# A change to a kernel

A Trainium2 kernel in Tile. Each change is traced through the code before it is run; then its result is given, and at the end why.

## The inputs

From the reference program:

~~~python
D_MODEL = 1024
BATCH = 1
SEQ = 1024
DEPTH = 2
N_MIXERS = 2
N_LRU = (DEPTH + 1) // 2
N_FOX = DEPTH // 2
D_RNN = D_MODEL
LRU_BLOCKS = 16
LRU_BLOCK_DIM = D_RNN // LRU_BLOCKS
CONV_WIDTH = 4
LRU_C = 8.0
N_HEADS = 16
HEAD_DIM = D_MODEL // N_HEADS
Q_BLOCK = 128
D_FF = 4 * D_MODEL
EPS = 1e-6
NEG_INF = -1e30
kernel_name = "hawk_fox_interleaved_trunk"
_drawn_inputs = setup_inputs
def setup_inputs(seed: int = 0) -> dict:
    key = jax.random.key(seed)
    ks = jax.random.split(key, 20)
    f32 = jnp.float32
    nrm = lambda k, shape, fan_in: jax.random.normal(k, shape, f32) * (fan_in ** -0.5)
    a0 = jax.random.uniform(ks[12], (N_LRU, D_RNN), f32, minval=0.9, maxval=0.999)
    return {
        "x": jax.random.normal(ks[0], (BATCH, SEQ, D_MODEL), f32),
        "mix_norm": 1.0 + 0.02 * jax.random.normal(ks[1], (DEPTH, D_MODEL), f32),
        "mlp_norm": 1.0 + 0.02 * jax.random.normal(ks[2], (DEPTH, D_MODEL), f32),
        "mlp_w1": nrm(ks[3], (DEPTH, D_MODEL, D_FF), D_MODEL),
        "mlp_w2": nrm(ks[4], (DEPTH, D_FF, D_MODEL), D_FF),
        "lru_w_in": nrm(ks[5], (N_LRU, D_MODEL, 2 * D_RNN), D_MODEL),
        "lru_conv_w": nrm(ks[6], (N_LRU, CONV_WIDTH, D_RNN), CONV_WIDTH),
        "lru_conv_b": 0.02 * jax.random.normal(ks[7], (N_LRU, D_RNN), f32),
        "lru_w_r": nrm(ks[8], (N_LRU, LRU_BLOCKS, LRU_BLOCK_DIM, LRU_BLOCK_DIM), LRU_BLOCK_DIM),
        "lru_b_r": 0.1 * jax.random.normal(ks[9], (N_LRU, LRU_BLOCKS, LRU_BLOCK_DIM), f32),
        "lru_w_i": nrm(ks[10], (N_LRU, LRU_BLOCKS, LRU_BLOCK_DIM, LRU_BLOCK_DIM), LRU_BLOCK_DIM),
        "lru_b_i": 0.1 * jax.random.normal(ks[11], (N_LRU, LRU_BLOCKS, LRU_BLOCK_DIM), f32),
        "lru_lambda": jnp.log(a0) - jnp.log1p(-a0),
        "lru_w_out": nrm(ks[13], (N_LRU, D_RNN, D_MODEL), D_RNN),
        "fox_w_in": nrm(ks[14], (N_FOX, D_MODEL, 3 * D_MODEL + N_HEADS), D_MODEL),
        "fox_b_f": jax.random.uniform(ks[15], (N_FOX, N_HEADS), f32, minval=1.0, maxval=6.0),
        "fox_q_gain": 1.0 + 0.02 * jax.random.normal(ks[16], (N_FOX, HEAD_DIM), f32),
        "fox_k_gain": 1.0 + 0.02 * jax.random.normal(ks[17], (N_FOX, HEAD_DIM), f32),
        "fox_w_out": nrm(ks[18], (N_FOX, D_MODEL, D_MODEL), D_MODEL),
    }
def setup_inputs(seed=0):
    import zlib
    import numpy as np
    out = dict(_drawn_inputs(seed))
    spreads = {}
    factors = {'mix_norm': 4.195,
     'lru_b_r': 5.683,
     'lru_b_i': 3.745,
     'fox_q_gain': 8.0,
     'fox_k_gain': 8.0,
     'mlp_norm': 3.873}
    for name, (base, spread) in spreads.items():
        noise = np.random.default_rng([zlib.crc32(name.encode()), seed]).standard_normal(out[name].shape)
        drawn = base * np.exp(spread * noise) if base else spread * noise
        out[name] = __import__('jax').numpy.asarray(drawn.astype(out[name].dtype))
    for name, factor in factors.items():
        out[name] = (out[name] * factor).astype(out[name].dtype)
    return out
~~~

## The kernel

This version passes the check below. Parts that the changes do not touch are left out, as marked.

~~~python
# ... lines 1 to 4 stand in the diff
from concourse.masks import make_identity
from concourse._compat import with_exitstack
F32 = mybir.dt.float32
F32R = mybir.dt.float32r
AF = mybir.ActivationFunctionType
ALU = mybir.AluOpType
PSUM = bass.MemoryType.PSUM
DRAM = bass.MemoryType.DRAM
P = 128
# ... lines 14 to 17 left out
def tile_trunk(
    ctx: ExitStack,
# ... lines 20 to 34 left out
    fox_w_in: bass.AP,
# ... lines 36 to 40 left out
):
    nc = tc.nc
    S = x.shape[1]
    D = x.shape[2]
    FF = mlp_w1.shape[2]
    NH = fox_b_f.shape[1]
    HD = D // NH
    HPT = P // HD
    KT = D // P
    TT = S // P
    H = S // 2
    HB = H // P
    NCH = FF // D
    HALVES = (slice(0, H), slice(H, S))
    const = ctx.enter_context(tc.tile_pool(name="const", bufs=1))
    dram = ctx.enter_context(tc.tile_pool(name="dram", bufs=1, space=DRAM))
    def scope(name, side=None):
        return tc.tile_pool(name=name, bufs=1, side=side, reuse_waits="tile")
    now = {}
    psum = ctx.enter_context(tc.tile_pool(name="psum", bufs=1, space=PSUM))
    BANKS = {"pj": (0, 1), "sc": (2, 3), "tp": (4, 5), "mn": (6,), "pv": (7,),
             "out": (0, 1, 2, 3, 6, 7, 4, 5)}
    taken = {}
    def bank(tag):
        if isinstance(tag, str):
# ... lines 66 to 75 stand in the diff
    ones_h = const.tile([P, P], F32R, name="ones_h")
    pcol = const.tile([P, 2 * P], F32, name="pcol")
    sp8 = const.tile([P, 2, KT], F32, name="sp8")
    eps = const.tile([P, 1], F32, name="eps")
    nc.gpsimd.memset(eps, EPS)
    rho = const.tile([P, S], F32, name="rho")
    unit = const.tile([P, 1], F32, name="unit")
    nc.gpsimd.memset(unit, 1.0)
# ... lines 84 to 109 stand in the diff
    def pair_tiles(pool, tag):
        return [
            (
                pool.tile([P, S], F32R, tag=f"{tag}h{k}", name=f"{tag}h{k}"),
                pool.tile([P, S], F32R, tag=f"{tag}l{k}", name=f"{tag}l{k}"),
            )
            for k in range(KT)
        ]
    def gain_split(dst, src, g, sl):
        xh, xl = dst
        nc.scalar.activation(xh[:, sl], src, AF.Identity, scale=g)
        nc.vector.scalar_tensor_tensor(
            xl[:, sl], src, g, xh[:, sl].bitcast(F32), ALU.mult, ALU.subtract
        )
    def sumsq_add(ssq, src, first, hf, tmp):
        acc = ssq[:, HALVES[hf]]
        if first:
            nc.scalar.activation(acc, src, AF.Square)
        else:
            sq = tmp("sq")
            nc.scalar.activation(sq, src, AF.Square)
            nc.gpsimd.tensor_tensor(acc, acc, sq, ALU.add)
    def rsqrt(dst, v, bias, tmp, table):
        t = tmp("rs")
        with tc.issue_after(table):
            nc.scalar.activation(t, v, AF.Ln, bias=bias)
            nc.scalar.activation(dst, t, AF.Exp, scale=-0.5)
        t = tmp("rs")
        nc.scalar.activation(t, dst, AF.Square)
        nc.vector.scalar_tensor_tensor(t, v, bias, t, ALU.add, ALU.mult)
        nc.vector.tensor_scalar(t, t, -0.5, 1.5, ALU.mult, ALU.add)
        nc.vector.tensor_tensor(dst, dst, t, ALU.mult)
    def ln_exp_table():
        return tc.keep_in_program_order(
            nc.scalar.preload_act_table_set("natural_log_exp_and_others")
        )
    def mean_bcast(sq, ones, tmp, tag="mn"):
# ... lines 147 to 159 stand in the diff
            tag = share.get(name, name)
            return pool.tile([P, H], dt, tag=tag, name=f"t_{name}", bufs=bufs.get(tag, 1))
        return tmp
# ... lines 163 to 170 stand in the diff
        tmp = temps(st, sq=2)
        xt = []
        def load_x(hf):
            for t in range(hf * HB, (hf + 1) * HB):
                xt.append(st.tile([P, D], F32, name=f"xt{t}"))
                nc.sync.dma_start(xt[t], x[0, t * P:(t + 1) * P, :])
        prows = []
        for i in range(2):
            prows.append(st.tile([P, P], F32, name=f"prow{i}"))
            nc.vector.memset(prows[i], 0.0)
        n_rows = [0, 0]
        def rows(i, name, *aps):
            cols[name] = i * P + n_rows[i]
            c0 = 0
            for ap in aps:
                n, w = ap.shape
                nc.scalar.dma_start(prows[i][n_rows[i]:n_rows[i] + n, c0:c0 + w], ap)
                c0 += w
            n_rows[i] += n
        def to_columns(i):
            ps = bank("mn")
# ... lines 192 to 199 left out
        first_w = [load_w(lru_w_in[0], 0, c0) for c0 in (D, 0)]
        load_x(1)
        rows(1, "mlp", mlp_norm.rearrange("l (k p) -> (l k) p", p=P))
# ... lines 203 to 210 left out
        nc.vector.memset(cst[:, 0, :], 1.0 / D)
        nc.vector.memset(cst[:, 1, :], 0.0)
        for j in range(HPT):
            hs_ = slice(j * HD, (j + 1) * HD)
            nc.vector.memset(cst[hs_, 1, hs_], 1.0 / HD)
        nc.vector.tensor_copy(ones_d, cst[:, 0, :])
        nc.vector.tensor_copy(ones_h, cst[:, 1, :])
        def lru_rates():
            lam = pcol[:, cols["lam"]:cols["lam"] + KT]
            s1 = st.tile([P, KT], F32, name="s1")
            s2 = st.tile([P, KT], F32, name="s2")
            s3 = st.tile([P, KT], F32, name="s3")
            s4 = st.tile([P, KT], F32, name="s4")
            nc.vector.scalar_tensor_tensor(s1, lam, -1.0, lam, ALU.mult, ALU.min)
            nc.scalar.activation(s1, s1, AF.Sigmoid)
            nc.vector.tensor_scalar(s2, s1, -1.0, 2.0, ALU.mult, ALU.add)
            nc.vector.reciprocal(s2, s2)
            nc.vector.tensor_tensor(s2, s2, s1, ALU.mult)
            nc.vector.tensor_tensor(s3, s2, s2, ALU.mult)
            n_terms = 10
            nc.vector.memset(s4, 2.0 / (2 * n_terms - 1))
            for j in range(n_terms - 2, -1, -1):
                nc.vector.tensor_tensor(s4, s4, s3, ALU.mult)
                nc.vector.tensor_scalar(s4, s4, 1.0, 2.0 / (2 * j + 1), ALU.mult, ALU.add)
            nc.vector.tensor_tensor(s4, s4, s2, ALU.mult)
            nc.vector.tensor_scalar(s1, lam, -1.0, 0.0, ALU.mult, ALU.max)
            nc.vector.tensor_tensor(s4, s4, s1, ALU.add)
            nc.vector.tensor_scalar(sp8[:, 0, :], s4, 8.0, None, ALU.mult)
            nc.vector.tensor_scalar(sp8[:, 1, :], s4, -8.0, None, ALU.mult)
        ssq = st.tile([P, S], F32, name="ssq")
        for hf in range(2):
            sl = HALVES[hf]
            xk = []
            for k in range(KT):
                ps = bank(("tp", "sc", "pv", "tp", "sc")[k % 5])
# ... lines 246 to 250 left out
                gain_split(acts[k], ps, col("mix", k), sl)
                xk.append(st.tile([P, H], F32, tag="xk", name="xk", bufs=2 * KT))
                nc.vector.tensor_copy(xk[k], ps)
                sumsq_add(ssq, xk[k], k == 0, hf, tmp)
                nc.sync.dma_start(x_sp[k][:, sl], xk[k])
            norm_rho(ssq, hf, tmp)
            if hf == 0:
                to_columns(1)
                lru_rates()
        for v, r0 in ((1.0, 0), (-1.0, 4)):
            rows_v = st.tile([NH, 2, S], F32, tag="pm", name="pm", bufs=2)
            nc.gpsimd.memset(rows_v, v)
# ... lines 263 to 283 stand in the diff
            nc.vector.tensor_tensor(t, a, b, ALU.subtract)
            return t
        yield "p1", x11
        yield "p2", x21
        t1 = made(x12, x11)
        yield "p5", t1
        t2 = made(x22, t1)
        yield "p6", t2
        yield "p7", made(x22, x12)
        yield "p3", x22
        yield "p4", made(x21, t2)
    def strassen(nd, load, right, evict, sp, n_s, behind=None):
# ... lines 296 to 310 stand in the diff
                return s2
            if p in ("p5", "p7"):
                return kept[u][0 if p == "p5" else 2]
            if p == "p3":
                a12 = raw(12, u)
                nc.vector.tensor_tensor(a12, a12, kept[u][1], ALU.subtract)
                return a12
            return raw({"p1": 11, "p2": 12, "p4": 22}[p], u)
        def new_banks(n):
            n_sets = 8 // nd
            s = (sets[0] + min(n, n_sets - 1)) % n_sets
            return [bank(s * nd + q) for q in range(nd)]
        banks = {}
        for p in PRODUCTS:
            if p in ("p1", "p2", "p5"):
                banks[p] = new_banks(("p1", "p2", "p5").index(p))
            else:
                banks[p] = banks["p5" if p == "p3" else "p1"]
            fresh = p in ("p1", "p2", "p5")
            for u in range(nu):
                src = left(p, u)
                w = weight_unit(src)
                for ii in range(ni):
                    i = u * ni + ii
                    x = right(p, i)
                    for q in range(nd):
                        c = (ii * nd + q) * P
                        wh, wl = w[:, 0, c:c + P], w[:, 1, c:c + P]
                        ps = banks[p][q]
                        go = dict(skip_group_check=not fresh)
                        nc.tensor.matmul(ps, wh, x[:, 0], start=fresh and i == 0, stop=False, **go)
                        nc.tensor.matmul(ps, wl, x[:, 0], start=False, stop=False, **go)
                        nc.tensor.matmul(ps, wh, x[:, 1], start=False, stop=i == NP - 1, **go)
# ... lines 344 to 347 left out
        sets[0] += min(3, 8 // nd - 1)
    def mixer_out(name, w2d, ys, g0, close):
        tu = ops_st.enter_context(scope(f"tu_{name}"))
        units = {
            p: [
                tu.tile([P, 2, H], F32R, name=f"u{p}{i}") if i < NP - 1 or p == "p1" else None
                for i in range(NP)
# ... lines 355 to 357 left out
        ssq = rho
        order = [i + a * NP for i in range(NP) for a in range(2)]
        ND = 3
        with scope(f"tp_{name}") as tp:
            tmp = temps(tp)
            xs, begun, last = {}, {}, None
            def prepare(i):
                for (a, hf), xd in xs.items():
                    nc.scalar.activation(
                        xd, xd, AF.Identity, scale=col("mlp", g0 + i + a * NP)
                    )
                new = lambda: tp.tile([P, H], F32, tag="t", name="t", bufs=3)
# ... lines 370 to 396 stand in the diff
                if n >= ND:
                    begin(d)
                a, i = divmod(d, NP)
                for hf in range(2):
# ... lines 401 to 407 stand in the diff
                    xs[a, hf] = xd
                if n % 2:
                    if i == NP - 1:
                        close()
                        last = ops_st.enter_context(scope(f"tv_{name}", "right"))
# ... lines 413 to 419 stand in the diff
            def norm():
                for hf in range(2):
                    norm_rho(rho, hf, lambda n, dt=F32: hp.tile(
                        [P, H], dt, tag="t", name=f"t_{n}", bufs=6), hf)
            for g in range(FF // (4 * P)):
                held, h = {}, {}
                def load(blk, u):
                    nh, kh = blk // 10 - 1, blk % 10 - 1
                    r, c = (kh * NP + 2 * u) * P, (4 * g + 2 * nh) * P
                    return w1[r:r + 2 * P, c:c + 2 * P].rearrange("(i p) n -> p i n", p=P)
                def store(p, q, t):
                    nc.sync.dma_start(hid[2 * g + q][PRODUCTS.index(p)], t)
                def hidden(key, q, c, hf):
                    t = hp.tile([P, H], F32, tag="h", name="h", bufs=8)
                    nc.vector.scalar_tensor_tensor(
                        t, c, 0.0, rho[:, HALVES[hf]], ALU.max, ALU.mult
# ... lines 436 to 438 left out
                def evict(p, q, ps):
                    if p in ("p1", "p6", "p5"):
                        held[p, q] = t = hp.tile([P, H], F32, tag="cp", name="cp", bufs=6)
                        nc.scalar.copy(t, ps)
# ... lines 443 to 445 left out
                    else:
                        t = held[{"p2": "p1", "p7": "p5", "p3": "p6"}[p], q]
                        nc.vector.tensor_tensor(t, ps, t, ALU.add)
                        hidden({"p2": 11, "p7": 22, "p3": 12}[p], q, t, p != "p2")
                    if p == "p4":
                        new = lambda: hp.tile([P, H], F32, tag="t", name="t", bufs=6)
                        for o, src in operand_sums(new, *(h[k, q] for k in (11, 12, 21, 22))):
                            store(o, q, src)
                strassen(2, load, lambda p, i: units[p][i], evict, sp, 2, None if g else norm)
        ops_st.close()
        between()
        with scope(f"t{layer}") as tp, scope(f"x{layer}") as xp, scope(f"q{layer}") as sp2:
            xs = [xp.tile([P, S], F32, name=f"x{d}") for d in range(KT)]
            sets[0] = 0
# ... lines 460 to 466 stand in the diff
                    j = NP * ch + u
                    r = (4 * (j // 2) + 2 * kh + j % 2) * P
                    return w2[r:r + P, nh * H:(nh + 1) * H].rearrange("(i p) n -> p i n", p=P)
# ... lines 470 to 476 stand in the diff
                    for n, hf, done in {
                        "p1": ((0, 0, False),), "p2": ((0, 0, True),), "p6": ((0, 1, False),),
                        "p5": ((1, 1, False),), "p7": ((1, 1, True),), "p3": ((0, 1, True),),
                        "p4": ((1, 0, True),),
                    }[p]:
                        d = q + n * NP
                        xd = xs[d][:, HALVES[hf]]
# ... lines 484 to 491 stand in the diff
        with scope("lru") as lp:
            def tmp(name, dt=F32):
                return lp.tile([P, S], dt, tag=name, name=f"l_{name}", bufs=1 + (name == "g"))
            graws = []
            for i in range(2):
                graws.append(lp.tile([P, 2, P], F32, name=f"graw{i}"))
                nc.gpsimd.memset(graws[i], 0.0)
            def gates(c, xc, xch, xcl, g, gh, gl):
                rg, ig = (tmp(bias) for bias in ("br", "bi"))
                for gi, (gt, bias) in enumerate(((rg, "br"), (ig, "bi"))):
                    for sl in HALVES:
                        ps = bank("tp")
# ... lines 504 to 510 left out
                a2 = tmp("a2")
                nc.scalar.activation(a2, rg, AF.Square)
                nc.vector.scalar_tensor_tensor(th, a2, 1.0, th, ALU.add, ALU.mult)
                nc.scalar.activation(th, th, AF.Sqrt)
                nc.gpsimd.tensor_tensor(ig, ig, xc, ALU.mult)
                nc.vector.tensor_tensor(ig, ig, th, ALU.mult)
                hs = tmp("hs")
                nc.vector.tensor_tensor_scan(hs, rg, ig, 0.0, ALU.mult, ALU.add)
                nc.vector.tensor_tensor(g, g, hs, ALU.mult)
                split_to(ys[c][0], ys[c][1], g)
            conv = None
            for c in range(KT):
                wx = load_w(lru_w_in[0], 0, D + c * P) if c else first_w[0]
                graw = graws[c % 2]
                for gi, gw in enumerate((lru_w_r, lru_w_i)):
                    for j in range(HPT):
                        js = slice(j * HD, (j + 1) * HD)
                        nc.sync.dma_start(graw[js, gi, js], gw[0, c * HPT + j])
                wg = load_w(lru_w_in[0], 0, c * P) if c else first_w[1]
                xp = lp.tile([P, 3 + S], F32, tag="xp", name="xp", bufs=1)
                nc.gpsimd.memset(xp[:, 0:3], 0.0)
                for hf in range(2):
                    ps = bank("pj")
                    project(ps, wx, acts, hf)
                    nc.vector.tensor_tensor(
                        xp[:, 3 + hf * H:3 + (hf + 1) * H], ps, rho[:, HALVES[hf]], ALU.mult
# ... lines 537 to 543 left out
                nc.vector.tensor_scalar(
                    xc, xp[:, 0:S], col("cw", c), col("cb", c), ALU.mult, ALU.add
                )
                for j in range(1, 4):
                    nc.vector.scalar_tensor_tensor(
                        xc, xp[:, j:j + S], col("cw", j * KT + c), xc, ALU.mult, ALU.add
# ... lines 550 to 552 left out
                g = tmp("g")
                for hf in range(2):
                    ps = bank("sc")
                    project(ps, wg, acts, hf)
                    nc.vector.tensor_tensor(g[:, HALVES[hf]], ps, rho[:, HALVES[hf]], ALU.mult)
                nc.scalar.activation(g, g, AF.Gelu_apprx_tanh)
# ... lines 559 to 566 stand in the diff
    def operands():
        now["a"] = a_st.enter_context(scope("a1", "right"))
        acts2.extend(pair_tiles(now["a"], "a"))
    def fin0(p, d, hf, xd, tmp):
        sl = HALVES[hf]
        gain_split(acts2[d], xd, col("mix", KT + d), sl)
# ... lines 573 to 583 stand in the diff
        mask = fp.tile([P, H], F32, name="mask")
        nc.gpsimd.memset(mask, 0.0)
        nc.gpsimd.affine_select(
            out=mask[:, H - P:], in_=mask[:, H - P:], compare_op=ALU.is_ge, fill=NEG,
            base=0, pattern=[[-1, P]], channel_multiplier=1,
        )
        gqk = fp.tile([P, 1], F32, name="gqk")
        nc.vector.tensor_copy(gqk, col("qkg"))
        nc.vector.tensor_scalar(gqk[:HD], gqk[:HD], HD ** -0.5, None, ALU.mult)
        table = ln_exp_table().ins
        def head_norm(ps, gain, hf):
            n = tmp("hn")
# ... lines 596 to 624 stand in the diff
                )
                nc.scalar.copy(k1[HD:, sl], n[HD:])
                nc.vector.tensor_tensor(
                    k1[:HD, sl], n[HD:], k1[HD:, sl].bitcast(F32), ALU.subtract
# ... lines 629 to 635 stand in the diff
            def half(hf):
                sl = HALVES[hf]
                ps = bank("pj")
                project(ps, w, acts2, hf)
                vn = tmp("sq")
                nc.vector.tensor_tensor(vn, ps, rho[:, sl], ALU.mult)
                pt = bank("mn")
                for b in range(HB):
                    nc.tensor.transpose(
                        pt[:, b * P:(b + 1) * P], vn[:, b * P:(b + 1) * P], ident
                    )
                src = pt.rearrange("p (b j d) -> p b j d", b=HB, j=HPT)
                for j in range(HPT):
                    vs = V[j][:, hf * HB:(hf + 1) * HB]
                    split_to(vs[:, :, 0, :], vs[:, :, 1, :], src[:, :, j, :])
            return V, half
        def softmax_rows(head, i):
            q1, q2, k1, k2 = head
            w = (i + 1) * P
            qs = slice(i * P, (i + 1) * P)
            E = fp.tile([P, S], F32, tag="E", name="E", bufs=4)
            mx = None
            cuts = [0, w] if w <= H else [0, min(H, w - 2 * P), w]
            for c0, c1 in zip(cuts, cuts[1:]):
                n = c1 - c0
                nn = max(n, 2 * P)
                ps = bank("sc")
                ks = slice(c0, c0 + nn)
                nc.tensor.matmul(ps[:, :nn], q1[:, qs], k1[:, ks], start=True, stop=False)
                nc.tensor.matmul(ps[:, :nn], q2[:, qs], k2[:, ks], start=False, stop=True)
                mc = fp.tile([P, 1], F32, tag="mx", name="mx", bufs=8)
                nc.vector.tensor_tensor_reduce(
                    E[:, c0:c1], ps[:, :n],
                    mask[:, H - n:] if c1 == w else zero.to_broadcast([P, n]),
                    -1.0, BIG if mx is None else mx, ALU.add, ALU.min, mc,
                )
                mx = mc
            den = fp.tile([P, 1], F32, tag="den", name="den", bufs=8)
            with tc.issue_after(table):
                nc.scalar.activation(
                    E[:, :w], E[:, :w], AF.Exp, bias=mx, scale=-1.0, accum_out=den
                )
            rden = fp.tile([P, 1], F32, tag="rden", name="rden", bufs=8)
            nc.vector.reciprocal(rden, den)
            nc.gpsimd.tensor_scalar(E[:, :w], E[:, :w], rden, 1.0, ALU.mult, ALU.mult)
            return E
        def transpose_rows(Es, b2, skip):
            pth = fp.tile([P, 2, 2, P], F32R, tag="pth", name="pth", bufs=PT_BUFS)
            ptl = fp.tile([P, 2, 2, P], F32R, tag="ptl", name="ptl", bufs=PT_BUFS)
            pt = bank("tp")
            for n, (bo, u) in enumerate(((1, 0), (1, 1), (0, 0), (0, 1))):
# ... lines 687 to 691 left out
            c0 = P if skip else 0
# ... lines 693 to 697 left out
            split_to(fh[:, c0:], fl[:, c0:], pt[:, c0:])
            return pth, ptl
        def weigh_values(po, V, pt, b2, first, last):
            for n, bo in enumerate((1, 0)):
                vb = V[:, 2 * b2 + bo].rearrange("p a d -> p (a d)")
                for m, src in enumerate(pt):
                    nc.tensor.matmul(
                        po[:, :2 * P], vb, src[:, n].rearrange("p u q -> p (u q)"),
                        start=first and n == 0 and m == 0, stop=last and n == 1 and m == 1,
                    )
        def put_out(h, g, po):
            lo = fp.tile([HD, 2 * P], F32, tag="lo", name="lo", bufs=2)
            nc.scalar.copy(lo, po[HD:, :2 * P])
            o = fp.tile([HD, 2 * P], F32, tag="o", name="o", bufs=2)
            nc.vector.tensor_tensor(o, po[:HD, :2 * P], lo, ALU.add)
            nc.sync.dma_start(
                o_sp[h // HPT, (h % HPT) * HD:(h % HPT + 1) * HD, g * 2 * P:(g + 1) * 2 * P], o
            )
        os_ = pair_tiles(now["a"], "a")
        def load_out(p):
            for sl in HALVES:
                o = tmp("hn")
                nc.sync.dma_start(o, o_sp[p][:, sl])
                split_to(os_[p][0][:, sl], os_[p][1][:, sl], o)
        heads, vals = {}, {}
        halves = {}
        def decay_rows(h):
# ... lines 725 to 758 stand in the diff
            nc.vector.scalar_tensor_tensor(lf, z, -1.0, z, ALU.mult, ALU.min)
            sig = nc.scalar.activation(lf, lf, AF.Sigmoid)
            with tc.issue_after(sig.ins):
                nc.scalar.activation(lf, lf, AF.Ln, scale=-1.0, bias=1.0)
            t = ln_exp_table().ins
            nc.vector.scalar_tensor_tensor(z, z, 0.0, lf, ALU.min, ALU.add)
            nc.vector.tensor_tensor_scan(
                lf, unit[:NH].to_broadcast([NH, S]), z, 0.0, ALU.mult, ALU.add
            )
            chi, clo = row("chi", F32R)[:NH], row("clo", F32R)[:NH]
            split_to(chi, clo, lf)
            nc.sync.dma_start(c_sp[:, 2], chi.bitcast(F32))
            nc.sync.dma_start(c_sp[:, 3], clo.bitcast(F32))
            return t
        def prepare(h, step):
# ... lines 774 to 785 stand in the diff
                        vals[p], halves["v"] = values(p)
                    halves["v"](hf)
        groups = [(h, g) for h in range(NH) for g in range(TT // 2)]
        rows_of = {}
        def scores(i):
            if i < len(groups):
                h, g = groups[i]
                rows_of[i] = [softmax_rows(heads[h], 2 * g + u) for u in range(2)]
        waiting = None
        def finish(w):
            if w is not None:
                h, g, b2, po, pt = w
# ... lines 798 to 817 stand in the diff
                    load_out(p)
            scores(i + 1)
            Es = rows_of.pop(i)
            po = bank("pv")
            for b2 in range(g + 1):
                pt = transpose_rows(Es, b2, b2 == g)
                finish(waiting)
# ... lines 825 to 831 stand in the diff
        late.append((d, hf, xd))
        if p not in ("p3", "p4"):
            return
        while late:
            d, hf, xd = late.pop(0)
            ps = bank(d % 4)
            for b in range(HB):
                nc.tensor.transpose(ps[:, b * P:(b + 1) * P], xd[:, b * P:(b + 1) * P], ident)
            y = tmp("sq")
            nc.scalar.copy(y, ps)
            nc.sync.dma_start(
# ... lines 843 to 849 stand in the diff
    "fox_b_f", "fox_q_gain", "fox_k_gain", "fox_w_out",
]
def kernel(**inputs):
    import numpy as _np
    import concourse.bacc as _bacc
    import concourse.tile as _tile
    from concourse import mybir as _mybir
    from concourse.bass_utils import run_bass_kernel_spmd as _run
    nc = _bacc.Bacc("TRN2", target_bir_lowering=False, num_devices=1)
    arrays, args = {}, []
    for name in _INS:
        a = _np.ascontiguousarray(inputs[name])
        arrays[f"in_{name}_dram"] = a
        args.append(
            nc.dram_tensor(
                f"in_{name}_dram", a.shape, _mybir.dt.from_np(a.dtype), kind="ExternalInput"
            ).ap()
        )
    shape = tuple(inputs["x"].shape)
    args.append(nc.dram_tensor("out_0_dram", shape, F32, kind="ExternalOutput").ap())
# ... lines 870 to 873 left out
~~~

## The check

Each version is built for the chip and then run in the instruction-level simulator with its race detector on. The run must end, and the outputs must be finite and agree with the reference within bounds. A version can fail by a data race, a semaphore race, a deadlock, NaN or inf, wrong values, a read of memory that it has not written, or a refusal by the build. The simulator fills memory that was never written with NaN and refuses most reads of bytes that still belong to an earlier tile. Tile gives a tile its slot at its first write; tiles of one tag take their slots in the order in which the code first writes them, while other ready work may be reordered; a deadlock over slots is found when the kernel is built.

## Change 1, to the kernel above

~~~diff
--- before.py
+++ after.py
@@ -1,4 +1,4 @@
-from contextlib import ExitStack, contextmanager
+from contextlib import ExitStack
 import concourse.bass as bass
 import concourse.tile as tile
 from concourse import mybir
@@ -66,10 +66,6 @@
             n = taken[tag] = taken.get(tag, -1) + 1
             tag = BANKS[tag][n % len(BANKS[tag])]
         return psum.tile([P, H], F32, tag=f"b{tag}", name=f"ps_b{tag}", bufs=1)
-    @contextmanager
-    def weights(name):
-        with scope(f"w_{name}") as now["w"]:
-            yield
     ident = const.tile([P, P], F32, name="ident")
     make_identity(nc, ident)
     ones_d = const.tile([P, P], F32R, name="ones_d")
@@ -84,26 +80,46 @@
     x_sp = dram.tile([KT, P, S], F32, name="x_sp")
     o_sp = dram.tile([KT, P, S], F32, name="o_sp")
     c_sp = dram.tile([NH, 6, S], F32, name="c_sp")
-    def split_w(raw):
-        wh = now["w"].tile([P, KT, P], F32R, tag="wh", name="wh", bufs=2)
-        wl = now["w"].tile([P, KT, P], F32R, tag="wl", name="wl", bufs=2)
-        nc.scalar.copy(wh, raw)
-        nc.gpsimd.tensor_tensor(wl, raw, wh.bitcast(F32), ALU.subtract)
-        return wh, wl
-    def load_w(w2d, r0, c0):
-        raw = now["w"].tile([P, KT, P], F32, tag="raw", name="raw", bufs=2)
-        nc.sync.dma_start(
-            raw, w2d[r0:r0 + D, c0:c0 + P].rearrange("(k p) n -> p k n", p=P)
-        )
-        return split_w(raw)
-    def project(ps, w, acts, hf):
-        wh, wl = w
-        sl = HALVES[hf]
-        n = len(acts)
-        for k, (xh, xl) in enumerate(acts):
-            nc.tensor.matmul(ps, wh[:, k, :], xh[:, sl], start=k == 0, stop=False)
-            nc.tensor.matmul(ps, wl[:, k, :], xh[:, sl], start=False, stop=False)
-            nc.tensor.matmul(ps, wh[:, k, :], xl[:, sl], start=False, stop=k == n - 1)
+    turn = [0]
+    def raw_unit(src, pool=None, bufs=4):
+        t = (pool or wpool).tile([P, H], F32, tag="raw", name="wraw", bufs=bufs)
+        nc.sync.dma_start(t.rearrange("p (i n) -> p i n", n=src.shape[2]), src)
+        return t
+    def split_unit(src, hl, sub=None):
+        nc.scalar.copy(hl[:, 0], src)
+        (sub or nc.vector).tensor_tensor(hl[:, 1], src, hl[:, 0].bitcast(F32), ALU.subtract)
+        return hl
+    def weight_unit(src, shared=True):
+        turn[0] += 1
+        eng = nc.vector if shared and turn[0] % 7 in (1, 3, 5) else nc.gpsimd
+        hl = wpool.tile([P, 2, H], F32R, tag="whl", name="whl", bufs=4)
+        return split_unit(src, hl, eng)
+    def load_w(w2d, r0, *c0s, shared=False):
+        n = P // len(c0s)
+        ws = []
+        for u in range(2):
+            r = r0 + u * KT // 2 * P
+            if len(c0s) == 1:
+                t = raw_unit(
+                    w2d[r:r + H, c0s[0]:c0s[0] + P].rearrange("(k p) n -> p k n", p=P)
+                )
+            else:
+                t = wpool.tile([P, H], F32, tag="raw", name="wraw", bufs=4)
+                for j, c0 in enumerate(c0s):
+                    nc.sync.dma_start(
+                        t.rearrange("p (k j n) -> p k j n", j=len(c0s), n=n)[:, :, j],
+                        w2d[r:r + H, c0:c0 + n].rearrange("(k p) n -> p k n", p=P),
+                    )
+            ws.append(weight_unit(t, shared))
+        return ws
+    def project(ps, ws, acts, hf, ks=range(KT)):
+        for k in ks:
+            w, c = ws[k // (KT // 2)], k % (KT // 2) * P
+            wh, wl = w[:, 0, c:c + P], w[:, 1, c:c + P]
+            xh, xl = (a[:, HALVES[hf]] for a in acts[k])
+            nc.tensor.matmul(ps, wh, xh, start=k == 0, stop=False)
+            nc.tensor.matmul(ps, wl, xh, start=False, stop=False)
+            nc.tensor.matmul(ps, wh, xl, start=False, stop=k == KT - 1)
     def split_to(hi, lo, src):
         nc.scalar.copy(hi, src)
         nc.vector.tensor_tensor(lo, src, hi.bitcast(F32), ALU.subtract)
@@ -147,13 +163,15 @@
         sh = tmp("sh", F32R)
         sl = tmp("sl", F32R)
         split_to(sh, sl, sq)
-        ps = bank(tag)
-        nc.tensor.matmul(ps, ones, sh, start=True, stop=False)
-        nc.tensor.matmul(ps, ones, sl, start=False, stop=True)
-        return ps
+        def sums():
+            ps = bank(tag)
+            tc.keep_in_program_order(nc.tensor.matmul(ps, ones, sh, start=True, stop=False))
+            nc.tensor.matmul(ps, ones, sl, start=False, stop=True)
+            return ps
+        return sums
     def norm_rho(ssq, hf, tmp, tag="mn"):
         sl = HALVES[hf]
-        ps = mean_bcast(ssq[:, sl], ones_d, tmp, tag)
+        ps = mean_bcast(ssq[:, sl], ones_d, tmp, tag)()
         rsqrt(rho[:, sl], ps, eps, tmp, ln_exp_table().ins)
     def temps(pool, share={}, **bufs):
         def tmp(name, dt=F32):
@@ -163,8 +181,8 @@
     cols = {}
     nc.scalar.preload_act_table_set("natural_log_exp_and_others")
     ops_st = ctx.enter_context(ExitStack())
+    wpool = ctx.enter_context(scope("w"))
     first_st = ctx.enter_context(ExitStack())
-    first_st.enter_context(weights("first"))
     apool = first_st.enter_context(scope("a0"))
     acts = pair_tiles(apool, "a")
     with scope("start") as st:
@@ -263,21 +281,7 @@
             nc.scalar.dma_start(c_sp[:, r0:r0 + 2], rows_v)
     PRODUCTS = ("p1", "p2", "p6", "p5", "p7", "p3", "p4")
     NP = KT // 2
-    turn, sets = [0], [0]
-    def split_unit(pool, tag, bufs, src, sub=None, hl=None):
-        if hl is None:
-            hl = pool.tile([P, 2, H], F32R, tag=tag, name=tag, bufs=bufs)
-        nc.scalar.copy(hl[:, 0], src)
-        (sub or nc.vector).tensor_tensor(hl[:, 1], src, hl[:, 0].bitcast(F32), ALU.subtract)
-        return hl
-    def raw_unit(src):
-        t = now["w"].tile([P, H], F32, tag="raw", name="wraw", bufs=6)
-        nc.sync.dma_start(t.rearrange("p (i n) -> p i n", n=src.shape[2]), src)
-        return t
-    def weight_unit(src):
-        turn[0] += 1
-        eng = nc.gpsimd if turn[0] % 7 in (0, 2, 4, 6) else nc.vector
-        return split_unit(now["w"], "whl", 5, src, eng)
+    sets = [0]
     def operand_sums(tile, x11, x12, x21, x22):
         def made(a, b):
             t = tile()
@@ -296,15 +300,15 @@
         ni = 4 // nd
         nu = NP // ni
         kept = {}
-        def raw(blk, u):
-            return raw_unit(load(blk, u))
+        def raw(blk, u, *where):
+            return raw_unit(load(blk, u), *where)
         def total(tag, a, b, op):
             t = sp.tile([P, H], F32, tag=tag, name=tag, bufs=n_s)
             nc.vector.tensor_tensor(t, a, b, op)
             return t
         def left(p, u):
             if p == "p6":
-                a21, a22, a11 = raw(21, u), raw(22, u), raw(11, u)
+                a21, a22, a11 = (raw(blk, u, sp, 4) for blk in (21, 22, 11))
                 s1 = total("s1", a21, a22, ALU.add)
                 s2 = total("s2", s1, a11, ALU.subtract)
                 kept[u] = s1, s2, total("s3", a11, a21, ALU.subtract)
@@ -370,27 +374,13 @@
                 for p, src in operand_sums(new, xs[0, 0], xs[0, 1], xs[1, 0], xs[1, 1]):
                     if units[p][i] is None:
                         units[p][i] = last.tile([P, 2, H], F32R, name=f"u{p}{i}")
-                    split_unit(None, None, None, src, hl=units[p][i])
+                    split_unit(src, units[p][i])
             def begin(d):
-                ws = []
-                for u in range(2):
-                    r = u * NP * P
-                    ws.append(weight_unit(raw_unit(
-                        w2d[r:r + NP * P, d * P:(d + 1) * P].rearrange("(k p) n -> p k n", p=P)
-                    )))
+                ws = load_w(w2d, 0, d * P, shared=True)
                 ps = [bank("out") for hf in range(2)]
                 begun[d] = ws, ps
                 for hf in range(2):
-                    out_part(d, hf, range(KT - 1))
-            def out_part(d, hf, ks):
-                ws, ps = begun[d]
-                for k in ks:
-                    w, c = ws[k // NP], k % NP * P
-                    wh, wl = w[:, 0, c:c + P], w[:, 1, c:c + P]
-                    yh, yl = (y[:, HALVES[hf]] for y in ys[k])
-                    nc.tensor.matmul(ps[hf], wh, yh, start=k == 0, stop=False)
-                    nc.tensor.matmul(ps[hf], wl, yh, start=False, stop=False)
-                    nc.tensor.matmul(ps[hf], wh, yl, start=False, stop=k == KT - 1)
+                    project(ps[hf], ws, ys, hf, range(KT - 1))
             for d in order[:ND]:
                 begin(d)
             for n, d in enumerate(order):
@@ -401,7 +391,7 @@
                     sl = HALVES[hf]
                     xd = tp.tile([P, H], F32, tag="x", name="x", bufs=4)
                     nc.sync.dma_start(xd, x_sp[d][:, sl])
-                    out_part(d, hf, [KT - 1])
+                    project(begun[d][1][hf], begun[d][0], ys, hf, [KT - 1])
                     nc.vector.tensor_tensor(xd, begun[d][1][hf], xd, ALU.add)
                     nc.sync.dma_start(x_sp[d][:, sl], xd)
                     sumsq_add(ssq, xd, d == 0, hf, tmp)
@@ -413,7 +403,7 @@
                     prepare(i)
         return units
     hid = [dram.tile([7, P, H], F32, name=f"hid{j}") for j in range(FF // (2 * P))]
-    def mlp(layer, units, final, between, after):
+    def mlp(layer, units, final, between):
         w1, w2 = mlp_w1[layer], mlp_w2[layer]
         with scope(f"s{layer}") as sp, scope(f"h{layer}") as hp:
             sets[0] = 1
@@ -460,7 +450,7 @@
             def load_x(n, hf):
                 for d in range(n * NP, (n + 1) * NP):
                     nc.sync.dma_start(xs[d][:, HALVES[hf]], x_sp[d][:, HALVES[hf]])
-            tmp = temps(xp, {"sh": "sq", "sl": "sq", "rs": "sq"}, sq=3)
+            tmp = temps(xp, sq=3)
             for ch in range(NCH):
                 def load(blk, u):
                     nh, kh = blk // 10 - 1, blk % 10 - 1
@@ -470,7 +460,7 @@
                 def right(p, i):
                     t = tp.tile([P, H], F32, tag="traw", name="traw", bufs=6)
                     nc.sync.dma_start(t, hid[NP * ch + i][PRODUCTS.index(p)])
-                    return split_unit(tp, "thl", 6, t)
+                    return split_unit(t, tp.tile([P, 2, H], F32R, tag="thl", name="thl", bufs=6))
                 def evict(p, q, ps):
                     if ch == q == 0 and p in ("p1", "p2", "p6", "p7"):
                         load_x(*{"p1": (0, 0), "p2": (0, 1), "p6": (1, 1), "p7": (1, 0)}[p])
@@ -484,8 +474,6 @@
                         nc.vector.tensor_tensor(xd, ps, xd, ALU.add)
                         if done and ch == NCH - 1:
                             final(p, d, hf, xd, tmp)
-                    if p == "p3" and q == 3 and ch == NCH - 1:
-                        after(tmp)
                 strassen(4, load, right, evict, sp2, 4)
     with ExitStack() as ys_st:
         ys = pair_tiles(ys_st.enter_context(scope("ys", "right")), "b")
@@ -559,8 +547,6 @@
                 conv = c, xc, xch, xcl, g, gh, gl
             gates(*conv)
         first_st.close()
-        mw_st = ctx.enter_context(ExitStack())
-        mw_st.enter_context(weights("m0"))
         units = mixer_out("b0", lru_w_out[0], ys, 0, ys_st.close)
     a_st = ctx.enter_context(ExitStack())
     acts2, begun = [], set()
@@ -573,11 +559,10 @@
         sumsq_add(rho, xd, hf not in begun, hf, tmp)
         begun.add(hf)
         nc.sync.dma_start(x_sp[d][:, sl], xd)
-    mlp(0, units, fin0, operands, lambda tmp: norm_rho(rho, 1, tmp, 2))
-    mw_st.close()
+    mlp(0, units, fin0, operands)
     PT_BUFS = 3
-    PREP_AT = (0, 1, 3)
-    with weights("fox"), scope("fox") as fp:
+    PREP_AT = (0, 1, 2, 3)
+    with scope("fox") as fp:
         tmp = temps(fp, {"rs": "sh", "hf": "sl"}, hn=2, sq=2, sh=2)
         zero = fp.tile([P, 1], F32, name="zero")
         nc.gpsimd.memset(zero, 0.0)
@@ -596,29 +581,29 @@
             nc.vector.tensor_tensor(n, ps, rho[:, HALVES[hf]], ALU.mult)
             sq = tmp("sq")
             nc.scalar.activation(sq, n, AF.Square)
-            f = tmp("hf")
-            pm = mean_bcast(sq, ones_h, tmp)
-            rsqrt(f, pm, eps, tmp, table)
-            nc.vector.scalar_tensor_tensor(n, n, gain, f, ALU.mult, ALU.mult)
-            return n
+            sums = mean_bcast(sq, ones_h, tmp)
+            def rest():
+                f = tmp("hf")
+                rsqrt(f, sums(), eps, tmp, table)
+                nc.vector.scalar_tensor_tensor(n, n, gain, f, ALU.mult, ALU.mult)
+                return n
+            return rest
         def query_key(h):
-            raw = now["w"].tile([P, KT, P], F32, tag="raw", name="raw", bufs=2)
-            for j in range(2):
-                c0 = j * D + h * HD
-                nc.sync.dma_start(
-                    raw[:, :, j * HD:(j + 1) * HD],
-                    fox_w_in[0][:, c0:c0 + HD].rearrange("(k p) n -> p k n", p=P),
-                )
-            w = split_w(raw)
+            w = load_w(fox_w_in[0], 0, h * HD, D + h * HD)
             q1, q2, k1, k2 = (
                 fp.tile([np_, S], F32R, tag=n, name=n, bufs=3)
                 for n, np_ in (("q1", P), ("q2", HD + 4), ("k1", P), ("k2", HD + 4))
             )
-            def half(hf):
-                sl = HALVES[hf]
+            rest = {}
+            def begin(hf, between=None):
                 ps = bank("pj")
                 project(ps, w, acts2, hf)
-                n = head_norm(ps, gqk, hf)
+                if between:
+                    between(hf)
+                rest[hf] = head_norm(ps, gqk, hf)
+            def end(hf):
+                sl = HALVES[hf]
+                n = rest[hf]()
                 nc.scalar.copy(q1[:HD, sl], n[:HD])
                 nc.vector.tensor_tensor(
                     q2[:HD, sl], n[:HD], q1[:HD, sl].bitcast(F32), ALU.subtract
@@ -629,7 +614,7 @@
                 )
                 nc.sync.dma_start(q1[HD:, sl].bitcast(F32), q1[:HD, sl].bitcast(F32))
                 nc.sync.dma_start(k2[:HD, sl].bitcast(F32), k1[HD:, sl].bitcast(F32))
-            return (q1, q2, k1, k2), half
+            return (q1, q2, k1, k2), begin, end
         def values(p):
             w = load_w(fox_w_in[0], 0, 2 * D + p * P)
             V = [fp.tile([P, TT, 2, HD], F32R, tag="v", name="v", bufs=4) for j in range(HPT)]
@@ -725,34 +710,35 @@
             _, q2, _, k2 = heads[h]
             nc.sync.dma_start(q2[HD:, :].bitcast(F32), c_sp[h, 2:6])
             nc.sync.dma_start(k2[HD:, :].bitcast(F32), c_sp[h, 0:4])
+        def row(name, dt=F32):
+            return fp.tile([P, S], dt, tag="E", name=name, bufs=4)
         def decay():
-            raw = now["w"].tile([P, KT, P], F32, tag="raw", name="raw", bufs=2)
+            Q = 32
+            M = Q + NH
+            raw = row("raw")[:, :KT * M].rearrange("p (k m) -> p k m", m=M)
             nc.vector.memset(raw, 0.0)
             nc.sync.dma_start(
                 raw[:, :, :NH], fox_w_in[0][:, 3 * D:].rearrange("(k p) n -> p k n", p=P)
             )
-            Q = 32
-            w = now["w"].tile([P, KT, P], F32R, tag="wh", name="wf", bufs=2)
+            w = row("wf", F32R)[:, :KT * M].rearrange("p (k m) -> p k m", m=M)
             nc.scalar.copy(w, raw)
             nc.gpsimd.tensor_tensor(
-                w[:, :, Q:Q + NH], raw[:, :, :NH], w[:, :, :NH].bitcast(F32), ALU.subtract
+                w[:, :, Q:M], raw[:, :, :NH], w[:, :, :NH].bitcast(F32), ALU.subtract
             )
-            def row(name, dt=F32):
-                return fp.tile([P, S], dt, tag="E", name=name, bufs=4)
             z = row("z")[:NH]
             for hf in (1, 0):
-                if hf == 0:
-                    norm_rho(rho, 0, tmp)
                 sl = HALVES[hf]
                 ps = bank("pj")
                 for k, a2 in enumerate(acts2):
                     for m in range(2):
                         nc.tensor.matmul(
-                            ps, w[:, k, :], a2[m][:, sl],
+                            ps[:M], w[:, k, :], a2[m][:, sl],
                             start=k == 0 and m == 0, stop=k == KT - 1 and m == 1,
                         )
-                nc.scalar.copy(z[:, sl], ps[Q:Q + NH])
+                nc.scalar.copy(z[:, sl], ps[Q:M])
                 nc.vector.tensor_tensor(z[:, sl], ps[:NH], z[:, sl], ALU.add)
+            return z
+        def decay_sums(z):
             nc.vector.tensor_tensor(z, z, rho[:NH], ALU.mult)
             nc.vector.tensor_scalar(z, z, 1.0, col("bf")[:NH], ALU.mult, ALU.add)
             lf = row("lf")[:NH]
@@ -774,12 +760,14 @@
             if h >= NH:
                 return
             if step == 0:
-                heads[h], halves["qk"] = query_key(h)
+                heads[h], halves["begin"], halves["end"] = query_key(h)
                 if h > 1:
                     decay_rows(h)
             if step < 2:
-                halves["qk"](step)
-            else:
+                halves["begin"](step)
+            if step in (1, 2):
+                halves["end"](step - 1)
+            if step > 2:
                 p, hf = divmod(h + 1, HPT)
                 if p < NH // HPT:
                     if hf == 0:
@@ -798,20 +786,25 @@
                 weigh_values(po, vals[h // HPT][h % HPT], pt, b2, b2 == 0, b2 == g)
                 if b2 == g:
                     put_out(h, g, po)
-        heads[0], first_qk = query_key(0)
-        first_qk(1)
-        table = decay()
-        first_qk(0)
+        heads[0], first_qk, end_qk = query_key(0)
+        rho_of = lambda hf: norm_rho(rho, hf, tmp)
+        first_qk(1, rho_of)
+        z = decay()
+        end_qk(1)
+        first_qk(0, rho_of)
+        table = decay_sums(z)
         vals[0], first_v = values(0)
-        for hf in range(2):
-            first_v(hf)
-        for hf in range(2):
-            prepare(1, hf)
-            decay_rows(hf)
+        first_v(0)
+        end_qk(0)
+        first_v(1)
+        for step in range(3):
+            prepare(1, step)
+        for h in range(2):
+            decay_rows(h)
         scores(0)
         for i, (h, g) in enumerate(groups):
-            for step in range(3):
-                if g == PREP_AT[step] and (h > 0 or step == 2):
+            for step in range(4):
+                if g == PREP_AT[step] and (h > 0 or step == 3):
                     prepare(h + 1, step)
             if h == NH - 1 and g == 1:
                 for p in range(KT - 1):
@@ -825,7 +818,6 @@
                 waiting = (h, g, b2, po, pt)
         finish(waiting)
         load_out(KT - 1)
-    mw_st.enter_context(weights("m1"))
     units = mixer_out("b1", fox_w_out[0], os_, KT, a_st.close)
     late = []
     def fin1(p, d, hf, xd, tmp):
@@ -843,7 +835,7 @@
                 out[0, HALVES[hf], d * P:(d + 1) * P].rearrange("(b p) n -> p b n", p=P),
                 y.rearrange("p (b n) -> p b n", b=HB),
             )
-    mlp(1, units, fin1, lambda: None, lambda tmp: None)
+    mlp(1, units, fin1, lambda: None)
 _INS = [
     "x", "mix_norm", "mlp_norm", "mlp_w1", "mlp_w2", "lru_w_in", "lru_conv_w", "lru_conv_b",
     "lru_w_r", "lru_b_r", "lru_w_i", "lru_b_i", "lru_lambda", "lru_w_out", "fox_w_in",
~~~

### Trace

1. The hunks in order.
 - Import: `contextmanager` is dropped, and `weights` goes with it.
 - Helpers: `split_w`, the old `load_w` and the old `project` give way to `raw_unit`, `split_unit`, `weight_unit`, `load_w` and `project` over `[P, 2, H]` units. Tags `raw` and `whl` have 4 buffers each in `wpool`.
 - `mean_bcast` now returns a closure `sums`. The split into `sh` and `sl` runs at once; bank `mn` and the two matmuls come at the call.
 - `wpool` is opened once, before `first_st`.
 - Strassen: the raws of p6 move to `sp` with 4 buffers.
 - `mixer_out`: `out_part` becomes `project` with `ks`.
 - `mlp`: `after` goes, and `temps(xp, sq=3)` has no sharing.
 - Fox: `PREP_AT` has four steps, `head_norm` is cut into begin and rest, and `query_key` returns `begin` and `end`.
 - `decay`: `raw` and `wf` move to tag `E` with width M = 48; `decay_sums` is separate.
 - `prepare` and the start-up order are rewritten.

2. Names. `first_w[0]` is now a list of two units, and `project(ps, wx, acts, hf)` takes k 0..3 from unit 0 and 4..7 from unit 1, with c = k % 4 * 128. `H` is 512, so `w2d[r:r + H, ...]` is four k-blocks; for u = 1, r = 1 * 8 // 2 * 128 = 512. That is right. For two column sets, n = 64 and the view "p (k j n)" has k = 4, so each 128-wide block holds q then k columns. `weight_unit(src)` in strassen uses `shared=True` by default, and GpSimd or VectorE reads and writes only SBUF there. No name is left without a definition: `now["a"]` stays, and `now["w"]` is no longer read in the printed lines.

3. Do three opened output columns fit `whl` with 4 buffers? `begin` for three d writes six units. Unit 0 of each is read only for k 0..3, all inside `range(KT - 1)`, so it is released after `begin`. Unit 1 waits for k = 7. At the third d, units 1 of the first two are held, leaving two slots for the new pair. From n = 3 on, earlier d are finished before the next `begin`. Slots come from a free pool, so this fits. PSUM holds 3 * 2 = 6 of 8 banks.

4. Space. `wpool` is 4 * 2 + 4 * 4 = 24 KiB per partition. The old first scope held raw, wh and wl, 2 * 4 KiB each, also 24. The old MLP scope held 6 * 2 + 5 * 4 = 32; the new one holds 24 plus 8 in `sp`. Growth is nil there. In fox the old users were the 24 KiB of raw, wh and wl. Nothing grows.

5. `decay`. `raw` and `wf` are [P, S] tiles of tag `E` cut to 8 * 48 = 384 columns. `memset` fills all of `raw`, the DMA fills columns 0..15, and the copy writes all of `wf`, so columns 16..31 are zero. The matmul writes `ps[:M]`, partitions 0..47, and the reads are `ps[Q:M]` (32..47) and `ps[:NH]`. All are written. Tag `E` order: raw, wf, z, lf, chi, clo with 4 slots. chi reuses raw, which is dead after the subtraction; clo reuses wf, dead after the last projection. `z` is kept by reference only through `decay_sums`. This closes.

6. rho at start. `first_qk(1, rho_of)` projects, then runs `norm_rho(rho, 1)`, then `head_norm` reads rho half 1; half 0 likewise. `decay_sums` multiplies by all of rho after both. The removed `after` call and the `norm_rho(rho, 0, tmp)` in `decay` are thus both replaced.

7. Now the deferred sums. The pool of temporaries is `temps(fp, {"rs": "sh", "hf": "sl"}, hn=2, sq=2, sh=2)`, and `tmp` takes `bufs.get(tag, 1)`. So tag `sh` has 2 slots, and tag `sl` has one, shared by the low half `sl` and by `f = tmp("hf")`. What do the live ranges look like when two halves overlap?
 First head: `first_qk(1)` writes sl for rho, whose sums follow at once, then sl for the head. Nothing of tag `sl` is written before `end_qk(1)`, which runs `sums()` before `rsqrt` first writes f. Then f is read by `scalar_tensor_tensor(n, n, gain, f, ...)` and freed. `first_qk(0)` and `end_qk(0)` are alike: `first_v` takes `sq` and bank `mn`, but no `sl`. No trouble for head 0.

8. Head 1: `for step in range(3): prepare(1, step)`.
 - Step 0: `begin(0)` writes sh0 and sl0.
 - Step 1: `halves["begin"](1)` comes first and writes sh1 and sl1. `halves["end"](0)` follows: sums0 into bank 6 (ps0), then Ln to rs, then Exp to f0.
 - Step 2: `end(1)`: sums1 into bank 6 (ps1), then f1.
 The order of first writes in tag `sl` is sl0, sl1, f0, f1, in one slot. sl1 needs sl0 freed; that takes sums0, which needs only sh0, sl0 and bank 6, so it can run early if the order kept for its matmul allows it. The projections in front on TensorE use banks 0 and 1 and do not need sl1. Up to here there is progress.

9. f0 next. It needs the slot that sl1 holds. sl1 is read by the second matmul of sums1, which writes ps1. `BANKS["mn"]` is `(6,)`, and `psum.tile(... bufs=1)` gives one slot, so ps1 cannot be first written before ps0 is released. The readers of ps0 are in `rsqrt`: the Ln activation, and `scalar_tensor_tensor(t, v, bias, t, ALU.add, ALU.mult)`, whose `t` is the Square of `dst`, that is of f0.
 The ring closes: f0 waits for sl1's release; that waits for sums1; that waits for bank 6; that waits for the Newton step on ps0; that waits for f0. No reordering helps, since first writes within a tag keep code order and every link is a data or slot dependency.

10. Can anything break the ring? Tag `sh` does have two slots, so rs for half 0 takes the freed sh0, and Ln runs; but Exp writes f0 and stops. The old code did the whole of `head_norm` for one half before the next, so f0 preceded sl1. Steady-state calls in `prepare(h + 1, step)` have the same order, but the first one, before `scores(0)`, is already stuck.

11. Weighing. Steps 2 to 6 leave no value, race or space fault, and the left-out lines do not bear on the ring, as `tmp`, `BANKS` and `rsqrt` are all printed. The one-slot tag `sl` against the single `mn` bank is a cycle over slots on every schedule, which Tile would find at build. The forecast is a deadlock.

Verdict before the run: it deadlocks (chance of passing: 5 in 100).

### Result

The version deadlocked.

~~~text
DeadlockException: Deadlock detected!
Tile ps_b6_8643 (needed by I-8644, InstMatmult from kernel.py::168) is waiting for a slot of tag 'b6' of pool 'psum' (bufs=1); all of that tag's slots are held by ps_b6_8624.
Tile t_hf_8623 (needed by I-8629, InstActivation from kernel.py::152) is waiting for a slot of tag 'sl' of pool 'fox' (bufs=1); all of that tag's slots are held by t_sl_8620.
Tile t_hn_9035 (needed by I-9036, InstTensorTensor from kernel.py::581) is waiting for a slot of tag 'hn' of pool 'fox' (bufs=2); all of that tag's slots are held by t_hn_8582, t_hn_8615.
Tile ps_b1_9299 (needed by I-9300, InstMatmult from kernel.py::120) is waiting for a slot of tag 'b1' of pool 'psum' (bufs=1); all of that tag's slots are held by ps_b1_9010.
Tile ps_b0_9434 (needed by I-9435, InstMatmult from kernel.py::120) is waiting for a slot of tag 'b0' of pool 'psum' (bufs=1); all of that tag's slots are held by ps_b0_9085.
Tile whl_9725 (needed by I-9726, InstTensorCopy from kernel.py::89) is waiting for a slot of tag 'whl' (without tag= or offset=, a tile's tag is its name) of pool 'w' (bufs=4); all of that tag's slots are held by whl_8865, whl_8870, whl_9419, whl_9425.
Tile wraw_10276 (needed by I-10277, InstDMACopy from kernel.py::109) is waiting for a slot of tag 'raw' of pool 'w' (bufs=4); all of that tag's slots are held by wraw_9723, wraw_9728, wraw_9852, wraw_9858.
If the tiles on a line above must be live at the same time, raise bufs= for their tag or give some of them another tag.
  line 862, in kernel: with _tile.TileContext(nc) as tc:
~~~

## Trying a fix

Step 9 found this ring: `t_hf_8623` waits on `t_sl_8620`, the low half from `begin(1)`, whose sums need `ps_b6_8643`, blocked by `ps_b6_8624`. `prepare` must finish half 0 before half 1 takes tag `sl`; a second slot would cost 2 KiB more per partition.

~~~diff
--- before.py
+++ after.py
@@ -764,8 +764,8 @@
                 if h > 1:
                     decay_rows(h)
+            if step in (1, 2):
+                halves["end"](step - 1)
             if step < 2:
                 halves["begin"](step)
-            if step in (1, 2):
-                halves["end"](step - 1)
             if step > 2:
                 p, hf = divmod(h + 1, HPT)
~~~

Tag `sl` now takes sl0, f0, sl1, f1, each dead before the next in code order; bank 6 is drained before the next sums. The sums stay one step behind their split. `hn` and `sh` have two slots each, and `whl` peaks at four units when `values` and `query_key` overlap. No bytes are added. What remains is a fault behind the deadlock, in the rewritten start-up or in a left-out line; the traced ranges make that less likely than a pass. Chance of passing: 84 in 100.

The patched version passed the check.

The pass confirms that finishing half 0 first breaks the ring. The patch cures the fault for the check and adds no buffers; the patched version was not run on a chip. It gives up one part of the change's order: in `prepare`, half 1's projection is no longer written ahead of half 0's sums. "`prepare` must finish half 0" is too strong: `f` of half 0 need only be first written before half 1's `sl`.

## Why change 1 failed

Where first writes within a tag keep code order, a tile in a one-slot tag must not come before one that its own slot's release depends on. `"hf": "sl"` with one slot makes half 0's `f` and half 1's `sl` such a pair, joined through the single `mn` bank. Before the change `head_norm` ran whole for one half, with its sums and its `f`, before the next half split anything.

On a chip. The build stops while the instructions are being ordered, so no program exists and nothing reaches a chip.

The trace in hindsight. The forecast of a deadlock was right. Steps 8 to 10 decided it and hold: they give the order "sl0, sl1, f0, f1, in one slot" and close the ring through `"mn": (6,)`.

Step 10's placing of the first stuck call before `scores(0)` fits the ids but is not named by the message. The failing build stopped before a run could test the values and races of steps 2 to 6. The patched version ran to a pass with those lines unchanged, so the check found no value, race or space fault in them.

To carry over. When a helper is cut into a begin and an end so that two calls overlap, list the first writes of each shared tag across both calls in code order. Then check that the tag's slots are never all held by tiles whose release waits for a tile later in that list, directly or through another slot such as the single `mn` bank here.
